# A change to a kernel

A Trainium2 kernel in Tile. Each change is traced through the code before it is run; then its result is given, and at the end why.

## The inputs

From the reference program:

~~~python
D_MODEL = 1024
BATCH = 1
SEQ = 512
DEPTH = 1
CHUNK = 64
D_MLSTM = D_MODEL // 2
D_POOL = D_MODEL - D_MLSTM
N_HEADS = 4
HEAD_DIM = D_MLSTM // N_HEADS
CONV_WIDTH = 4
POOL_WINDOWS = (2, 4, 8, 16)
N_POOL_GROUPS = len(POOL_WINDOWS)
POOL_GROUP_DIM = D_POOL // N_POOL_GROUPS
N_EXPERT_GROUPS = 4
EXPERTS_PER_GROUP = 8
N_EXPERTS = N_EXPERT_GROUPS * EXPERTS_PER_GROUP
TOP_K = 2
D_EXPERT = D_MODEL // 2
MOE_BLOCK = 128
EPS = 1e-6
COL_U = 0
COL_V = COL_U + D_MLSTM
COL_O = COL_V + D_MLSTM
COL_I = COL_O + D_MLSTM
COL_F = COL_I + N_HEADS
COL_P = COL_F + N_HEADS
IN_COLS = COL_P + D_POOL
DEPTH_2 = 2
N_A = DEPTH_2 // 2
N_B = DEPTH_2 - N_A
CHUNK_2 = 128
D_GATE = D_MODEL
N_GROUPS = 8
GROUP_DIM = D_GATE // N_GROUPS
N_HEADS_2 = 8
HEAD_DIM_2 = 64
V_DIM = 2 * HEAD_DIM_2
QK_WIDTH = N_HEADS_2 * 2 * HEAD_DIM_2
V_WIDTH = N_HEADS_2 * V_DIM
Q_BLOCK = 128
D_FF = int(math.ceil(8 * D_MODEL / 3 / 256) * 256)
_drawn_inputs = setup_inputs
def setup_inputs(seed=0):
    out = dict(first_inputs(seed))
    for name, value in second_inputs(seed + 1).items():
        if name != "x":
            out[name + "_2"] = value
    return out
def setup_inputs(seed=0):
    import zlib
    import numpy as np
    out = dict(_drawn_inputs(seed))
    spreads = {}
    factors = {'b_igate': 200.0,
     'b_router_group': 3.08,
     'b_router_expert': 2.745,
     'b_norm_2': 3.422,
     'b_lambda_2': 5.873,
     'b_subln_2': 3.441}
    for name, (base, spread) in spreads.items():
        noise = np.random.default_rng([zlib.crc32(name.encode()), seed]).standard_normal(out[name].shape)
        drawn = base * np.exp(spread * noise) if base else spread * noise
        out[name] = jnp.asarray(drawn.astype(out[name].dtype))
    for name, factor in factors.items():
        out[name] = (out[name] * factor).astype(out[name].dtype)
    return out
~~~

## The kernel

This version passes the check below. Parts that the changes do not touch are left out, as marked.

~~~python
import math
from contextlib import ExitStack
import numpy as np
import concourse.bass as bass
import concourse.bacc as bacc
import concourse.tile as tile
from concourse import mybir
from concourse.bass_utils import run_bass_kernel_spmd
F32 = mybir.dt.float32
F32R = mybir.dt.float32r
I32 = mybir.dt.int32
AF = mybir.ActivationFunctionType
OP = mybir.AluOpType
AX = mybir.AxisListType
S = 512
D = 1024
NT = 4
# ... lines 18 to 57 left out
def _consts():
    p = np.arange(128)
    parts = {
        "ident": np.eye(128),
# ... lines 62 to 96 left out
def layout(a):
# ... lines 98 to 139 left out
    for p in range(4):
        c = slice(p * 256, p * 256 + 256)
# ... lines 142 to 179 left out
class Stream:
    PAIRS = (("w0", "w1"), ("w2", "w3"))
    def __init__(self, K, order):
        self.K, self.order = K, order
        self.loaded = self.split = self.next = self.free = 0
# ... lines 185 to 188 left out
    def fill(self):
# ... lines 190 to 192 left out
        while self.loaded < self.stop:
# ... lines 194 to 198 left out
            t = self.K.sb(f"r{self.rturn}", [128, 2048])
            self.rturn += 1
            self.K.nc.sync.dma_start(t[:, :n], ap)
            self.raw[i] = t
            self.loaded += 1
    def _split(self, i, later=False):
        ap, n, kind, _, gain = self.order[i]
        K = self.K
# ... lines 207 to 209 left out
        hi, lo = K.sb(h, [128, 2048], F32R), K.sb(l, [128, 2048], F32R)
        raw = self.raw.pop(i)
        def piece(c, g):
            if g is None:
                K.act(hi[:, c], raw[:, c])
                K.tt(lo[:, c], raw[:, c], hi[:, c], OP.subtract)
            else:
                K.act(hi[:, c], raw[:, c], AF.Copy, scale=g)
                K.stt(lo[:, c], raw[:, c], g, hi[:, c], OP.mult, OP.subtract)
        if gain is not None:
            m, g = n // len(gain), lambda k: K.col(*gain[k])
# ... lines 221 to 223 left out
        self.rest = [lambda k=k: piece(slice(k * m, k * m + m), g(k)) for k in range(n // m)]
# ... lines 225 to 236 left out
    def get(self, later=False):
# ... lines 238 to 240 left out
        if later:
# ... lines 242 to 244 left out
            self.pair[i] = hi, lo = [self.K.sb(t, [128, 2048], F32R) for t in (h, l)]
            raw = self.raw.pop(i)
            self.K.act(hi[:, :n], raw[:, :n])
            self.rest = [lambda: self.K.tt(lo[:, :n], raw[:, :n], hi[:, :n], OP.subtract), lambda: self.done.add(i)]
            self.split = i + 1
# ... lines 250 to 252 left out
    def run(self, i=-1):
        while self.split < len(self.order):
            j, kind = self.split, self.order[self.split][2]
# ... lines 256 to 258 left out
            self.split += 1
        self.fill()
class Ring:
    PLACES = ("t0", "t1", "r1", "w2", "w3", "r0", "w0", "w1", "r2", "r3", "t2", "t3", ("a8", "a9"), ("a10", "a11"), ("a6", "a7"))
    def __init__(self, K):
        self.K, self.order, self.loaded, self.used, self.at, self.tiles = K, [], 0, 0, {}, {}
# ... lines 265 to 270 left out
    def fill(self, most=1000):
        K = self.K
        while self.loaded < min(most, len(self.order), self.used + len(self.PLACES)):
# ... lines 274 to 276 left out
            if p >= 30:
                src = K.ap["we"][FIRST[p - 30] * 6 + c]
            else:
                if p not in self.at:
                    self.at[p] = K.nc.sync.value_load(K.ordi[0:1, p:p + 1], min_val=0, max_val=6 * (NE - 1))
                src = K.ap["we"][bass.ds(self.at[p] + c, 1)].rearrange("o p c -> (o p) c")
            if isinstance(tags, str):
                t = K.sb(tags, [128, 2048])
                K.nc.sync.dma_start(t, src)
                self.tiles[i] = [t[:, k * 512:(k + 1) * 512] for k in range(4)]
            else:
                self.tiles[i] = []
                for h, tag in enumerate(tags):
                    t = K.sb(tag, [128, 1024])
                    K.nc.sync.dma_start(t, src[:, h * 1024:(h + 1) * 1024])
# ... lines 292 to 298 left out
class Pair:
    def __init__(self, *banks):
        self.banks = banks
    def __getitem__(self, i):
        return self.banks[i[1]][(i[0],) + tuple(i[2:])]
class Kern:
    def __init__(self, ctx, tc, ap, where):
        self.tc, self.nc, self.ap, self.where = tc, tc.nc, ap, where
        self.pool = ctx.enter_context(tc.tile_pool(name="sb", bufs=1))
        self.pp = ctx.enter_context(tc.tile_pool(name="ps", bufs=1, space=bass.MemoryType.PSUM))
        self.dr = ctx.enter_context(tc.tile_pool(name="dr", bufs=1, space=bass.MemoryType.DRAM))
# ... lines 310 to 314 left out
    def sb(self, tag, shape, dtype=F32, bufs=1):
        self.uid += 1
        return self.pool.tile(shape, dtype, name=f"{tag}_{self.uid}", tag=tag, bufs=bufs)
    def ps(self, i):
        return Pair(*[self.bank(2 + 2 * i + k) for k in range(2)])
    def bank(self, i):
        self.uid += 1
        return self.pp.tile([128, 512], F32, name=f"q{i}_{self.uid}", tag=f"q{i}", bufs=1)
    def banks4(self, i=None):
# ... lines 324 to 330 left out
        return [a[:, 0], a[:, 1], self.bank(0), self.bank(1)]
    def mm(self, out, l, r, start, stop):
        self.nc.tensor.matmul(out, lhsT=l, rhs=r, start=start, stop=stop)
    def mm3(self, out, l, r, start, stop):
        (lh, ll), (rh, rl) = l, r
        self.mm(out, lh, rh, start, False)
        self.mm(out, lh, rl, False, False)
        self.mm(out, ll, rh, False, stop)
    def act(self, out, in_, f=AF.Copy, **kw):
        return self.nc.scalar.activation(out, in_, f, **kw)
    def tt(self, out, a, b, op):
        return self.nc.vector.tensor_tensor(out=out, in0=a, in1=b, op=op)
# ... lines 343 to 354 left out
    def slot(self, i, shape, dtype=F32):
        return self.sb(f"a{i}", shape, dtype)
    def bc(self, ap, o, n):
        return bass.AP(tensor=ap.tensor, offset=ap.offset + o, ap=[[0, 128], [1, n]])
    def const(self, name):
        o, n = COFF[name]
        return self.cst[:, o:o + n]
# ... lines 362 to 383 left out
    def bcast_cols(self, out, cols, n):
        for i in range(n):
            self.nc.tensor.transpose(out[:, i * 128:(i + 1) * 128], cols[:, i:i + 1].to_broadcast([128, 128]),
                                     self.const("ident"))
    def stats_add(self, x, dt, tag="sqacc", scale=1.0):
# ... lines 389 to 391 left out
        else:
            t = self.sb("sqt", [128, S], bufs=2)
            self.act(t, x, AF.Square, scale=scale)
            self.tt(self.sq[tag], self.sq[tag], t, OP.add)
    def sums(self, out, tag="sqacc"):
        for t in range(NT):
            self.mm(out[:, t:t + 1], self.sq[tag][:, t * 128:(t + 1) * 128], self.const("ones")[:, :1], True, True)
    def rstd(self, bank, tag="sqacc"):
        self.sums(bank, tag)
        ms = self.sb("ms", [128, NT])
        self.ts(ms, bank[:, :NT], 1.0 / D, EPS, OP.mult, OP.add)
        return self.rsqrt(ms, NT, "rs")
    def rstd_last(self, b1, b2, between=lambda: None):
        for i, (q, b) in enumerate(((0, b1), (DT - 1, b2))):
            for t in range(NT):
                self.mm(b[:, t:t + 1], self.sq[q][:, t * 128:(t + 1) * 128], self.const("ones")[:, :1], True, True)
            if i == 0:
                m1 = self.sb("rf1", [128, NT])
                self.ts(m1, b[:, :NT], 1.0 / D, EPS, OP.mult, OP.add)
        between()
        ms = self.sb("ms", [128, NT])
        self.stt(ms, b2[:, :NT], 1.0 / D, m1, OP.mult, OP.add)
        return self.rsqrt(ms, NT, "rs")
    def square(self, d):
        t = self.sb("sqacc", [128, S]) if d == 0 else self.slot(9 + d % 4, [128, S]) if d % 4 in (1, 2) else self.sb("sqt", [128, S], bufs=2)
        self.act(t, self.xT[:, d], AF.Square)
# ... lines 418 to 422 left out
    def spread(self, bank, y):
        self.bcast_cols(bank, y, NT)
        r = self.sb("rstdB", [128, S])
        self.act(r, bank)
        return r
    def factor(self, f, at=None, rcol=None):
        half = self.half
        at = at or FACTOR_AT
        def steps():
# ... lines 432 to 435 left out
            bank = lambda: self.bank(0) if half == 0 else self.ps(0)[:, 0]
            y = self.rstd(bank())
# ... lines 438 to 441 left out
            f["r"] = self.spread(bank(), y)
        self.bg.append(steps())
    def split(self, hi, lo, x):
        self.act(hi, x)
        self.tt(lo, x, hi, OP.subtract)
# ... lines 447 to 460 left out
    def group(self, specs, acts, banks, weights_stationary=True, start=True, stop=True, done=None, ahead=None):
        for ci, kts in enumerate(specs):
# ... lines 463 to 468 left out
            for u, (i, o) in enumerate(units):
# ... lines 470 to 476 left out
                if weights_stationary:
                    c = slice(i * 512 + o * 128, i * 512 + o * 128 + 128)
                    self.mm3(banks[o], (wh[:, c], wl[:, c]), acts[kt], st, sp)
                else:
                    c, r = slice(o * 128, o * 128 + 128), slice(i * 512, i * 512 + 512)
# ... lines 482 to 485 left out
    def order(self):
        o = []
        def w(name, nraw=4, gain=None):
            k, i = self.where[name]
            o.append((self.ap[k][i], 2048 if k == "w2" else 1024, "split", nraw, gain))
        for j in range(8):
            o.append((self.ap["wa"][j], 932, "split", 2, None))
# ... lines 493 to 531 left out
    def load(self):
        nc, ap = self.nc, self.ap
        c1 = self.sb("E", [1, D], bufs=2)
# ... lines 535 to 541 left out
        self.xT = self.sb("xT", [128, DT, S])
        for q in range(4):
            nc.sync.dma_start(self.xT[:, 2 * q:2 * q + 2].rearrange("p a t -> p (a t)"), ap["x"][:, q * 1024:(q + 1) * 1024])
        self.ws = Stream(self, self.order())
        self.ada_n = [0, 0]
        self.ada_t = [self.sb(f"r{2 + i}", [128, 2, D]) for i in range(2)]
        self.ada_fill(2)
        self.ws.stop = 1
        self.ws.fill()
        self.ada_fill()
        self.ws.stop = self.ws.hold = self.wide
        self.ws.fill()
        self.small = self.sb("small", [128, NSMALL])
        self.gb = self.sb("gb", [4, 2])
        nc.gpsimd.dma_start(self.gb, ap["gb"])
        self.rbias = self.sb("rbias", [128, 36])
        nc.gpsimd.dma_start(self.rbias, self.bc(ap["rows"], 0, 36))
        self.rc = self.sb("rc", [1, 96 + NOVER])
        nc.gpsimd.dma_start(self.rc, ap["rconsts"])
        self.mod = self.sb("mod", [128, 48])
        self.fa = self.sb("fa", [128, 8])
    def ada_buf(self, k):
        return self.ada_t[k % 4 // 2][:, k % 2]
    def ada_fill(self, most=48):
        done, k = self.ada_n
        while k < min(most, 48, done + 4):
            self.nc.sync.dma_start(self.ada_buf(k), self.ap["w_ada"][k])
            k += 1
# ... lines 570 to 579 stand in the diff
    def tmp(self):
        return self.sb("ht", [128, S], bufs=2)
    def mixer(self):
        nc = self.nc
        xT = self.xT
        one = self.slot(0, [1, 128])
        nc.vector.memset(one, 1.0)
        self.crow = self.sb("E", [128, D], bufs=2)
        b = self.ps(0)
        for i in range(2):
            self.mm(b[:, i], one, self.c1[:, i * 512:(i + 1) * 512], True, True)
        for dt in range(DT):
            t = self.sq[dt] = self.slot(4 + dt, [128, S])
            self.act(t, xT[:, dt], AF.Square)
            if dt >= 6:
                i = dt - 6
                self.act(self.crow[:, i * 512:(i + 1) * 512], b[:, i])
            if dt > 1:
                self.tt(self.sq[dt % 2], self.sq[dt % 2], t, OP.add)
        self.sq[DT - 1] = self.sq[1]
        self.tt(self.fa, self.col("final_g", 0, 8), self.col("a_norm_2", 0, 8), OP.mult)
# ... lines 601 to 609 left out
        y = self.rstd_last(self.bank(0), self.bank(1), lambda: self.modulation(self.mod[:, 0:1]))
# ... lines 611 to 620 left out
        rB0 = self.bank(0)
        self.bcast_cols(rB0, y, NT)
        xrt = [self.slot(i, [128, 2, S]) for i in range(4)]
        xr = [xrt[j // 2][:, j % 2] for j in range(DT)]
        self.tt(xr[0], xT[:, 0], rB0, OP.mult)
# ... lines 626 to 628 left out
        for j in range(1, DT):
            if j < 2:
                self.tt(xr[j], xT[:, j], rB, OP.mult)
            else:
                nc.gpsimd.tensor_tensor(out=xr[j], in0=xT[:, j], in1=rB, op=OP.mult)
# ... lines 634 to 636 left out
            kw = dict(scale=A1[:, j:j + 1], bias=self.mod[:, 8 + j:9 + j])
            t = self.tmp()
            self.act(hl[j][0], xr[j], AF.Identity, **kw)
            self.act(t, xr[j], AF.Identity, **kw)
            return t
        t = operand(0)
        self.tt(hl[0][1], t, hl[0][0], OP.subtract)
        acc(1)
        scales(1)
        t = operand(1)
        for j in range(DT):
            wh, wl = w
            if 1 <= j < 6:
                scales(j + 2)
            if j < 7:
                w = self.ws.get()
                self.tt(hl[j + 1][1], t, hl[j + 1][0], OP.subtract)
            if j == 0:
                scales(j + 2)
            if j < 6:
# ... lines 657 to 663 stand in the diff
            xh, xl = hl[j]
            for i in range(3) if j == 0 else (None,):
                for o in (4, 5, 6, 7, 0, 1, 2, 3):
                    c = slice(o * 128, o * 128 + 128) if o < 4 else slice(512, 548) if o == 4 else slice(548 + (o - 5) * 128, 676 + (o - 5) * 128)
                    out = banks[o][:36] if o == 4 else banks[o]
                    if j:
                        self.mm3(out, (wh[:, c], wl[:, c]), hl[j], False, j == 7)
                    else:
                        self.mm(out, (wh, wh, wl)[i][:, c], (xh, xl, xh)[i], i == 0, False)
        gs = self.sb("gs", [36, S])
        self.act(gs, banks[4][:36])
        pr = [self.slot(10 + i, [128, 2, S]) for i in range(2)]
        praw, pw = [pr[0][:, 0], pr[0][:, 1], pr[1][:, 0]], pr[1][:, 1]
        for g in range(3):
            self.act(praw[g], banks[5 + g])
        vtt = [self.slot(4 + i, [128, 2, 2, 257]) for i in range(2)]
        vT = [vtt[t // 2][:, t % 2] for t in range(NT)]
        for t in vtt:
            nc.vector.memset(t[:, :, :, 128:129], 1.0)
        uct = [self.slot(i, [128, 2, S]) for i in range(2)]
        uc = [uct[h // 2][:, h % 2] for h in range(NH)]
        plt = [self.slot(2 + i, [128, 2, S]) for i in range(2)]
# ... lines 686 to 697 left out
        def pool(g, raw):
# ... lines 699 to 710 left out
            P.tensor_tensor(out=out, in0=out, in1=raw, op=OP.subtract)
# ... lines 712 to 718 left out
            taps(1)
            next(g)
            silu(0)
            silu(1)
            tap(2)
            tap(3)
            for _ in g:
                pass
            for _ in range(17):
                yield
            taps(2)
            taps(3)
            silu(2)
            silu(3)
            for g in range(3):
                pool(g, praw[g])
        self.bg.append(side())
        vb = self.banks4(1)
        self.group(self.HALVES, hl, vb, weights_stationary=False)
        for t in range(NT):
# ... lines 739 to 744 stand in the diff
            c = slice(k * 128, k * 128 + 128)
            self.mm3(b[:, 0], (wh[:, c], wl[:, c]), hl[k], k == 0, k == 7)
        self.act(praw[0], b[:, 0])
        pool(3, praw[0])
        bp = self.sb("bp", [128, 4])
        self.tt(bp, self.col("b_pool", 0, 4), self.col("pool_scale", 0, 4), OP.mult)
        def pool_out(g, b):
            self.mm(b, self.small_w("w_pool", g * 128, 128), pooled[g], True, True)
            self.act(pooled[g], b, AF.Identity, scale=self.col("pool_scale", g), bias=bp[:, g:g + 1])
        qk = []
        def query_key(h, b):
            self.mm(b[:, 0], self.small_w("w_q", h * 128, 128), uc[h], True, True)
            self.mm(b[:, 1], self.small_w("w_k", h * 128, 128), uc[h], True, True)
            t = self.slot(6 + h, [128, 2, S])
            self.act(t[:, 0], b[:, 0], AF.Copy, scale=128.0 ** -0.5)
            self.act(t[:, 1], b[:, 1])
            qk.append((t[:, 0], t[:, 1]))
        pool_out(0, b[:, 1])
        query_key(0, self.ps(2))
        pool_out(1, self.bank(0))
        self.gate_cols()
        query_key(1, self.ps(1))
        pool_out(2, self.bank(0))
# ... lines 768 to 778 left out
        def sigmoid(o):
            if o == 0:
                t = self.slot(10, [128, 2, S])
# ... lines 782 to 786 left out
        def pooled_parts():
            yield
            pool_out(3, self.bank(6))
            for g in range(4):
# ... lines 791 to 795 left out
                self.tt(lo, pooled[g], hi, OP.subtract)
# ... lines 797 to 801 left out
        def residual(bk, g, then=None):
            def done(o):
# ... lines 804 to 806 left out
                self.stt(xT[:, d], bk[o], self.mod[:, 16 + d:17 + d], xT[:, d], OP.mult, OP.add)
# ... lines 808 to 817 left out
        self.h2t = [self.slot(i, [128, 2, S]) for i in range(4)]
        h2 = [self.h2t[dt // 2][:, dt % 2] for dt in range(DT)]
        def logits(dt):
            for i in range(2):
                self.mm(self.lT[64 * i:64 * i + 36], self.small_w("w_r", (dt + i) * 36, 36), h2[dt + i], dt == 0, dt == 6)
        def shift():
            self.lT = self.ps(0)[:, 0]
            sb = self.ps(1)
            for dt in range(DT):
                self.mm(sb[:, 0, :36], self.mod[:, 32 + dt:33 + dt].to_broadcast([128, 128]), self.small_w("w_r", dt * 36, 36), dt == 0, dt == 7)
# ... lines 828 to 845 left out
        def then(d):
# ... lines 847 to 849 left out
            if d < 7:
                self.act(h2[d], xT[:, d], AF.Copy, scale=self.G2[:, d:d + 1])
            next(sq, None)
            if d == 7:
                self.rs = self.rstd_last(self.bank(3), self.bank(4))
                self.act(h2[d], xT[:, d], AF.Copy, scale=self.G2[:, d:d + 1])
# ... lines 856 to 879 left out
        self.stt(t, t, 1.0, self.crow, OP.mult, OP.mult, accum_out=out)
# ... lines 881 to 900 left out
    def gate_rows(self, gs):
        nc = self.nc
        self.rows_t = self.sb("E", [128, 2, S], bufs=2)
        fg, a = self.rows_t[:4, 0], self.rows_t[:4, 1]
        b, c = self.sb("W", [4, S], bufs=2), self.sb("W", [4, S], bufs=2)
# ... lines 906 to 915 left out
        self.stt(a, b, -1.0, a, OP.add, OP.subtract)
# ... lines 917 to 919 left out
        self.tt(c, c, a, OP.subtract)
        self.stt(fg, fg, 0.0, c, OP.min, OP.subtract)
        nc.vector.tensor_tensor_scan(a, fg, ig, 0.0, OP.add, OP.max)
        nc.vector.memset(c, 0.0)
        for t in range(NT):
            s = slice(t * 128, t * 128 + 128)
            nc.vector.tensor_tensor_scan(b[:, s], fg[:, s], c[:, s], 0.0, OP.add, OP.add)
        self.tt(ig, ig, b, OP.subtract)
        self.bm, self.gm, self.gi = fg, a, ig
        self.tt(fg, b, a, OP.subtract)
        self.td = self.sb("totd", [4, NH, NT])
        self.tt(self.td, self.const("ident")[:4, :4].unsqueeze(2).to_broadcast([4, NH, NT]),
                b[:, 127::128].unsqueeze(1).to_broadcast([4, NH, NT]), OP.mult)
    def gate_cols(self):
        nc = self.nc
        tr = self.bank(1)
        for t in range(NT):
            s = slice(t * 128, t * 128 + 128)
            nc.tensor.transpose(tr[:, 4 * t:4 * t + 4], self.gi[:, s], self.const("ident")[:4, :4])
            nc.tensor.transpose(tr[:, 16 + 4 * t:20 + 4 * t], self.gm[:, s], self.const("ident")[:4, :4])
        self.mm(tr[:, 32:48], self.const("ones")[:4, :], self.td.rearrange("p h c -> p (h c)"), True, True)
# ... lines 941 to 950 left out
    def mlstm(self, qk, vT, uc, so, yl):
        nc = self.nc
        num, bms = [None] * NH, [None] * NH
        Pa, Pb = self.slot(11, [128, 2, S]), self.sb("gs", [128, 256])
# ... lines 955 to 964 left out
        def row(h):
            while any(e[0] // 4 <= h - 2 and e[2] < 3 for e in live) or (b := take(0, 1)) is None:
                yield
            t = self.bank(b)
            self.mm(t, self.const("ident")[:4, h:h + 1].to_broadcast([4, 128]), self.bm, True, True)
            yield
            r = self.sb("sqt", [128, S], bufs=2)
# ... lines 972 to 974 left out
        def unit(h, t, b):
            n, c = (t + 1) * 128, slice(t * 128, t * 128 + 128)
            sp, bm = self.bank(b), bms[h]
            for j in range(t + 1):
                r = slice(j * 128, j * 128 + 128)
                self.mm(sp[:, r], qk[h][1][:, r], qk[h][0][:, c], True, True)
            W = self.sb("W", [128, S], bufs=2)
            self.stt(W[:, c], bm[:, c], self.colx[:, t, t, h:h + 1], self.const("mneg"), OP.add, OP.add)
            yield
            for j in range(t):
                self.act(W[:, j * 128:j * 128 + 128], bm[:, c], AF.Exp, bias=self.colx[:, j, t, h:h + 1])
            self.act(W[:, c], W[:, c], AF.Exp)
            yield
            self.tt(P[t][:, :n], sp[:, :n], W[:, :n], OP.mult)
# ... lines 989 to 993 left out
            pv = self.bank(b)
            for j in range(t + 1):
                self.mm(pv[:, :129], P[t][:, j * 128:(j + 1) * 128], vT[j][:, a, 128 * i:128 * i + 129], j == 0, j == t)
            yield
            if t == 0:
                num[h] = self.slot(5 + h, [128, NT, 128]) if h else self.rows_t[:, 1].rearrange("p (t e) -> p t e", t=NT)
# ... lines 1000 to 1005 left out
        def scales(h0):
            s = slice(h0, h0 + 2)
# ... lines 1008 to 1020 left out
        def output(h):
# ... lines 1022 to 1032 left out
            b = self.bank(i)
            for t in range(NT):
                nc.tensor.transpose(b[:, t * 128:(t + 1) * 128], num[h][:, t], self.const("ident"))
# ... lines 1036 to 1043 left out
            self.tt(lo, t1, hi, OP.subtract)
# ... lines 1045 to 1086 left out
    def route(self):
# ... lines 1088 to 1094 left out
        lb = self.bank(1)
        for t in range(NT):
            self.mm(lb[:, t * 36:t * 36 + 36], lT[:, t * 128:(t + 1) * 128], self.const("halves")[:100], True, True)
        self.h2d = self.dr.tile([S, D], F32, name="h2d")
        for t in range(NT):
            bk = self.ps((1, 2, 0)[t % 3])
            for dt in range(DT):
                nc.tensor.transpose(bk[:, dt // 4, (dt % 4) * 128:(dt % 4) * 128 + 128], h2[dt][:, t * 128:(t + 1) * 128],
                                    self.const("ident"))
            ht = self.slot(4 + t, [128, D])
            for i in range(2):
                self.act(ht[:, i * 512:(i + 1) * 512], bk[:, i], AF.Copy, scale=rs[:, t:t + 1])
            nc.sync.dma_start(self.h2d[t * 128:(t + 1) * 128], ht)
        self.xg = [self.slot(i, [128, D]) for i in range(2)]
# ... lines 1109 to 1139 left out
        for t in range(NT):
            self.mm(cb[:32, 0, 0:32], self.const("ones")[:, :32], Af[:, 2, t], t == 0, t == NT - 1)
        for t in range(NT):
            self.mm(cb[:32, 0, 32:33], Af[:, 2, t], self.const("ones")[:, :1], t == 0, t == NT - 1)
        rk = self.bank(0)
        self.mm(rk[:, :128], self.const("lower"), Af[:, 2].rearrange("p t e -> p (t e)"), True, False)
        for u in range(3):
            self.mm(rk[:, u * 32 + 32:128], self.const("ones"), Af[:, 2, u].unsqueeze(1).to_broadcast([128, 3 - u, 32]), False, u == 2)
# ... lines 1148 to 1152 left out
        self.ts(more[:, :32], self.const("ident")[:32, :32], place[:, 0:1], None, OP.mult)
        pb = cb[:, 1]
        self.mm(pb[:, 0:32], self.const("ones")[:32, :], more[:, :32], True, True)
        self.ts(more[:, 32:], self.const("places")[:32], place[:, 0:1], None, OP.is_equal)
        self.mm(cb[0:1, 0, 64:96], self.const("at6")[:32], more[:, 32:], True, True)
# ... lines 1158 to 1179 left out
        pay = self.sb("W", [128, 8, 2, NU], F32R, bufs=2)
        tab = self.bank(1)
        def onehots(blk):
# ... lines 1183 to 1186 left out
            oh = self.sb("E", [128, 8, 128], F32R, bufs=2)
# ... lines 1188 to 1191 left out
        def table(oh, out, v):
            for i in range(8):
                self.mm(out, oh[:, i], v(i // NT, i % NT), i == 0, i == 7)
# ... lines 1195 to 1200 left out
        self.tok = self.sb("tok", [128, NU])
# ... lines 1202 to 1204 left out
        def later():
            eg = self.sb("eg", [128, NT, 4])
            self.tt(eg, L[:, :, 0:4], gm.unsqueeze(2).to_broadcast([128, NT, 4]), OP.subtract)
# ... lines 1208 to 1211 left out
            self.tt(d, m2, m1, OP.subtract)
# ... lines 1213 to 1223 left out
            self.ts(self.tok, tab[:, 224:224 + NU], 1024.0, None, OP.add)
# ... lines 1225 to 1233 left out
            taken = self.sb("W", [128, 96], bufs=2)
            self.ts(taken, tab[:, 32:128], 0.0, None, OP.is_lt)
            yield
            self.mm(tab[0:1, 128:224], self.const("ones")[:, 0:1], taken, True, True)
            yield
            self.gidxo, self.sidxo = (self.sb(n, [128, 96], I32) for n in ("gidxo", "sidxo"))
            z = self.sb("W", [128, 96], bufs=2)
# ... lines 1241 to 1244 left out
            fp = self.sb("W", [1, 3, 96], bufs=2)
# ... lines 1246 to 1255 left out
            for i in range(2):
                lst = self.sb("E", [1, m, 96], bufs=2)
# ... lines 1258 to 1275 left out
    def scatter(self, y, idx):
        self.nc.gpsimd.indirect_dma_start(out=self.y2[:, :], out_offset=bass.IndirectOffsetOnAxis(ap=idx, axis=0),
# ... lines 1278 to 1282 left out
    def gated(self, yo, b, g):
        for i in range(2):
            self.stt(yo[:, i * 512:(i + 1) * 512], b[:, i], g, self.gf[i], OP.mult, OP.mult)
    def experts(self):
# ... lines 1287 to 1293 left out
        self.gf = [self.sb("sqt", [128, S], bufs=2) for _ in range(2)]
# ... lines 1295 to 1297 left out
        def parts(n):
            u = UNITS[n]
            return [slice(128 * i // len(u), 128 * (i + 1) // len(u)) for i in range(len(u))]
        def x_t(n):
            b = self.ps(1)
            x = self.xg[n % 2]
            for k in range(8):
                nc.tensor.transpose(b[:, k // 4, (k % 4) * 128:(k % 4) * 128 + 128], x[:, k * 128:(k + 1) * 128], self.const("ident"))
            t = XT[n] = self.slot(2, [128, D])
            self.turned(t, b)
        def products(n, out, lhs, first, last):
            c = parts(n)
            ts = self.ring.get(len(c))
            for i in range(4):
                for t, p in zip(ts, c):
                    self.mm(out[p], lhs[:, i * 128 + p.start:i * 128 + p.stop], t[i], first and i == 0, last and i == 3)
# ... lines 1314 to 1317 left out
        def act_t(n):
            b = self.bank(0)
            a = ACT[n]
            for k in range(4):
                nc.tensor.transpose(b[:, k * 128:k * 128 + 128], a[:, k * 128:(k + 1) * 128], self.const("ident"))
            t = ACT[n] = self.sb("gs", [128, 512])
            self.act(t, b)
        def down(n, between=None):
            t = ACT.pop(n)
            b = self.ps(2)
            yo = self.slot((5, 3)[n % 2], [128, D])
            i = UCOL[UNITS[n][0]]
            for g in range(2):
                products(n, b[:, g], t, True, True)
                self.tt(yo[:, g * 512:(g + 1) * 512], b[:, g], self.gf[g], OP.mult)
                if g == 0 and between:
                    between()
            if n < NU - 1:
                self.scatter(yo, self.sidx[:, i:i + 1])
            return yo
        def gate(n, banks):
            sg = self.slot(4, [128, 2, 512])
# ... lines 1340 to 1344 left out
        late = self.route_later()
        next(late)
        for n in range(NU - 1):
            banks = self.ps(0)
            gu(n, 0, banks)
            if n == 0:
                next(late)
            elif n > 1:
                act_t(n - 1)
            if n + 2 < NU:
                self.gather(n + 2)
            gu(n, 1, banks)
            if n > 1:
                next(late, None)
            gate(n, banks)
            x_t(n + 1)
            if n == 0:
                act_t(0)
                down(0)
            elif n > 1:
                down(n - 1)
# ... lines 1366 to 1391 stand in the diff
    def overflow(self):
        nc, tc = self.nc, self.tc
        _, (n,) = nc.values_load_multi_w_load_instructions(self.over[0:1, 0:1], min_val=0, max_val=NOVER)
        with tc.For_i(0, n, 1) as i:
            pr = self.sb("opr", [1, 2], I32)
            nc.vector.tensor_copy(pr[:, 0:1], self.over[0:1, bass.ds(i + 1, 1)])
            nc.vector.tensor_copy(pr[:, 1:2], self.over[0:1, bass.ds(i + 1 + NOVER, 1)])
            p = nc.vector.value_load(pr[0:1, 0:1], min_val=0, max_val=95)
            e = nc.sync.value_load(pr[0:1, 1:2], min_val=0, max_val=NE - 1)
            gi = self.sb("ogi", [128, 1], I32)
            nc.vector.tensor_copy(gi, self.gidxo[:, bass.ds(p, 1)])
            tok = self.sb("otok", [128, 1])
            nc.vector.tensor_copy(tok, gi)
            ga = self.sb("oga", [128, 1])
            nc.vector.tensor_copy(ga, self.gates[:, bass.ds(p + NU, 1)])
            x = self.slot(10, [128, D])
            nc.vector.memset(x, 0.0)
            nc.gpsimd.indirect_dma_start(out=x, out_offset=None, in_=self.h2d[:, :],
                                         in_offset=bass.IndirectOffsetOnAxis(ap=gi[:, 0:1], axis=0),
                                         bounds_check=S - 1, oob_is_err=False)
            b = self.ps(1)
            for k in range(8):
                nc.tensor.transpose(b[:, k // 4, (k % 4) * 128:(k % 4) * 128 + 128], x[:, k * 128:(k + 1) * 128], self.const("ident"))
            xt = self.slot(11, [128, D])
            self.turned(xt, b)
            def weights(c):
                src = self.ap["we"][bass.ds(e * 6 + c, 1)].rearrange("o p c -> (o p) c")
                ks = []
                for h in range(2):
                    w = self.slot((0, 1, 8, 9)[2 * (c % 2) + h], [128, 1024])
# ... lines 1422 to 1425 left out
            for c in range(4):
                w = weights(c)
                for k in range(4):
                    kk = 4 * (c // 2) + k
                    self.mm(gub[:, c % 2], xt[:, kk * 128:kk * 128 + 128], w[k], kk == 0, kk == 7)
            sg = self.slot(6, [128, 2, 512])
            self.act(sg[:, 0], gub[:, 0], AF.Silu)
            self.tt(sg[:, 1], sg[:, 0], gub[:, 1], OP.mult)
            b = self.bank(0)
            for k in range(4):
                nc.tensor.transpose(b[:, k * 128:k * 128 + 128], sg[:, 1, k * 128:(k + 1) * 128], self.const("ident"))
            at = self.slot(7, [128, 512])
            self.act(at, b)
            yb = self.ps(2)
            for g in range(2):
                w = weights(4 + g)
                for k in range(4):
                    self.mm(yb[:, g], at[:, k * 128:k * 128 + 128], w[k], k == 0, k == 3)
            yo, hot = self.slot(10, [128, D]), self.slot(11, [128, S])
            self.gated(yo, yb, ga)
            self.onehot(hot, tok)
            for d in range(DT):
                b = self.bank(4 + d % 2)
# ... lines 1449 to 1476 stand in the diff
        nc = self.nc
        self.ws.lazy = True
        xT = self.xT
        wsp, bsp = self.slot(8, [128, 8, 128]), self.slot(9, [128, D])
        nc.gpsimd.dma_start(wsp.rearrange("p g t -> p (g t)"), self.ap["wsp"])
        nc.gpsimd.dma_start(bsp, self.bc(self.ap["rows"], 36, D))
        rcol = self.sb("rcol", [128, NT])
        f = {}
        def factors():
            for _ in range(21):
                yield
                if self.late:
                    self.late.pop(0)()
            b = self.ps(2)
            r1 = self.sb("rf1", [128, NT])
            nc.vector.tensor_copy(r1, self.rstd(b[:, 0]))
            self.sums(b[:, 1], "gs")
            ms = self.sb("ms", [128, NT])
            self.stt(ms, b[:, 1, :NT], 1.0 / D, r1, OP.mult, OP.mult)
            self.tt(ms, ms, r1, OP.mult)
# ... lines 1497 to 1500 left out
        def ahead(t):
# ... lines 1502 to 1505 left out
            if t == NT - 2:
                for dt in range(DT):
                    self.late.append(lambda d=dt: self.stats_add(xT[:, d], d))
                    self.late.append(lambda d=dt: self.stats_add(xT[:, d], d, "gs", scale=self.col("final_g", d)))
                self.bg.append(factors())
        def residual():
            for dt in range(DT):
                yield
                yield
                self.stt(xT[:, dt], xT[:, dt], self.col("final_g", dt), f["r1B"], OP.mult, OP.mult)
        v = [self.slot(t, [128, D]) for t in range(NT)]
# ... lines 1517 to 1533 left out
        for t in range(NT):
            self.ts(v[t], v[t], mv[:, t, 0:1], y[:, t:t + 1], OP.subtract, OP.mult)
        zt = [self.slot(4 + i, [128, 2, S]) for i in range(4)]
        z = [zt[d // 2][:, d % 2] for d in range(DT)]
        zl = [None] * 8
        def gates(o, bk, g):
            while "rB" not in f:
                yield
            t = self.tmp() if o < 2 else self.sb("W", [128, S], bufs=2)
# ... lines 1543 to 1549 left out
            a = self.slot((8, 9, 10, 11, 0, 1, 2, 3)[4 * g + o], [128, 2, S], F32R)
# ... lines 1551 to 1554 left out
            self.tt(lo, t, hi, OP.subtract)
        def spreads():
# ... lines 1557 to 1561 left out
            f["r1B"] = self.sb("sqt", [128, S], bufs=2)
# ... lines 1563 to 1566 left out
            for g in range(8):
                b = self.bank(g % 2)
                for t in range(NT):
                    self.mm(b[:, t * 128:(t + 1) * 128], v[t][:, g * 128:(g + 1) * 128], wsp[:, g], True, True)
# ... lines 1571 to 1585 left out
    def residual_stage(self, specs, acts, gain=None, last=True, plain=False):
        hl = self.tpairs() if gain is not None or plain else None
        for g in range(2):
            bk = self.banks4()
            def done(o, bk=bk, g=g):
                d = 4 * g + o
                x = self.xT[:, d]
# ... lines 1593 to 1602 left out
                if plain:
                    self.tt(lo, x, hi, OP.subtract)
                else:
                    self.stt(lo, x, gain(d), hi, OP.mult, OP.subtract)
            self.group(specs, acts, bk, done=done)
            if last and hl is not None:
                for d in range(4 * g, 4 * g + 4):
                    self.late.append(lambda d=d: self.stats_add(self.xT[:, d], d))
# ... lines 1611 to 1613 left out
    def ffn(self, l, hl, gain=None, plain=False):
# ... lines 1615 to 1617 left out
        for s, n in enumerate(FSL):
            aa = [self.slot(j, [128, 2, S], F32R) for j in range(n)]
            al = [(a[:, 0], a[:, 1]) for a in aa]
            for q in range(n // 2):
                bk, T = self.banks4(), {}
                def done(o, bk=bk, T=T, q=q):
                    while "r" not in f:
                        yield
                    t = self.tmp() if o < 2 else self.sb("W", [128, S], bufs=2)
# ... lines 1627 to 1637 left out
                    self.tt(lo, g, hi, OP.subtract)
# ... lines 1639 to 1644 left out
    def attention(self, hl):
# ... lines 1646 to 1652 left out
        kt = [self.slot(i, [128, 2, S]) for i in range(4)]
        qt = [self.slot(4 + i, [128, 2, S]) for i in range(4)]
        kT = [kt[h // 2][:, h % 2] for h in range(8)]
        qT = [qt[h // 2][:, h % 2] for h in range(8)]
        v = [self.slot(8 + t, [128, D]) for t in range(NT)]
# ... lines 1658 to 1662 left out
        def lambdas():
# ... lines 1664 to 1670 left out
            self.tt(l1, ls[:, 1:2], ls[:, 0:1], OP.subtract)
# ... lines 1672 to 1675 left out
        for j, (n, p) in enumerate(self.QKV):
            bk = self.banks4(0 if j else None)
            if n == "qk":
# ... lines 1679 to 1688 left out
                if p == 0:
                    self.drain()
                    b = self.bank(1)
                    self.mm(b[:, 0:1], self.const("ones")[0:1, :], l1, True, True)
# ... lines 1693 to 1699 left out
            for u, (k, t) in enumerate([(k, t) for k in range(4) for t in range(NT)] + [(k, t) for t in range(NT) for k in range(4, 8)]):
                if u % 2:
                    self.ws.tick()
                c, r = slice(t * 128, t * 128 + 128), slice(k * 256, k * 256 + 256)
# ... lines 1704 to 1712 left out
        for g in range(2):
            bk = self.banks4(0)
            def done(o, bk=bk, g=g):
                x = self.xT[:, 4 * g + o]
# ... lines 1717 to 1721 left out
    def heads(self, qT, kT, v, nlam, sg, ol):
# ... lines 1723 to 1726 left out
        Ea, Eb, Ec = self.sb("E", [128, 2, S], bufs=2), self.sb("E", [128, 2 * S], bufs=2), self.sb("gs", [128, 2, 256])
# ... lines 1728 to 1730 left out
        def softmax(k):
# ... lines 1732 to 1734 left out
            for i in range(2):
                r = slice(64 * i, 64 * i + 64)
                self.mm(sp[:, i, :n], qT[h][r, t * 128:(t + 1) * 128], kT[h][r, :n], True, True)
# ... lines 1738 to 1753 left out
            tp = self.bank(0)
            for j in range(t + 1):
                nc.tensor.transpose(tp[:, j * 128:(j + 1) * 128], E[t][:, 0, j * 128:(j + 1) * 128], self.const("ident"))
# ... lines 1757 to 1761 left out
        def norm(h, y):
            b = self.bank(1)
# ... lines 1764 to 1766 left out
            a = self.slot(h // 2 + 4 * (h % 2), [128, 2, S], F32R)
            ol[h] = (a[:, 0], a[:, 1])
            self.split(*ol[h], t)
        def tail(h):
# ... lines 1771 to 1773 left out
            av = self.bank(1)
            for j in range(NT):
                self.mm(av[:, j * 128:], v[j][:, h * 128:(h + 1) * 128], aTb[h % 2][:, j, j * 128:], j == 0, j == NT - 1)
# ... lines 1777 to 1779 left out
            sq = self.sb("sqt", [128, S], bufs=2)
# ... lines 1781 to 1784 left out
            b = self.bank(1)
            for j in range(NT):
                self.mm(b[:, j:j + 1], sq[:, j * 128:(j + 1) * 128], self.const("ones")[:, :1], True, True)
# ... lines 1788 to 1799 left out
        while k < 32 or live or tails:
# ... lines 1801 to 1811 left out
            if k < 32 and clock >= started + ATT_PACE and k // 4 < self.ready[0] and (k == 0 or at[k - 1] >= 2) and (k < 4 or at[k - 4] >= 7):
                if k % 4 == 0:
                    Lh[k // 4] = self.sb("W", [128, S], bufs=2)
# ... lines 1815 to 1821 left out
            if tails:
                try:
                    next(tails[0])
                except StopIteration:
                    tails.pop(0)
            clock += 1
            yield
    def finish(self):
        nc = self.nc
        self.drain()
        y = self.rstd_last(*[self.bank(i) for i in ((1, 0) if self.half else (2, 3))])
        rB = self.bank(1 if self.half else 2)
        self.bcast_cols(rB, y, NT)
        for dt in range(DT):
            o = self.slot(dt, [128, S])
            self.stt(o, self.xT[:, dt], self.col("final_norm_2", dt), rB, OP.mult, OP.mult)
            (nc.sync if dt % 2 else nc.scalar).dma_start(self.ap["out"][dt], o)
def build(nc, ap, where):
    with tile.TileContext(nc) as tc, ExitStack() as ctx:
        K = Kern(ctx, tc, ap, where)
        K.load()
# ... lines 1843 to 1848 stand in the diff
        K.ffn(1, hl)
        K.finish()
def program(arrs, where):
    nc = bacc.Bacc("TRN2", target_bir_lowering=False, num_devices=1)
    ap = {}
    for n, v in arrs.items():
        ap[n] = nc.dram_tensor(f"in_{n}", v.shape, mybir.dt.from_np(v.dtype), kind="ExternalInput").ap()
    ap["out"] = nc.dram_tensor("out_0_dram", (DT, 128, S), F32, kind="ExternalOutput").ap()
    build(nc, ap, where)
    return nc
def kernel(**inputs):
    arrs, where = layout({k: np.asarray(v) for k, v in inputs.items()})
    nc = program(arrs, where)
    r = run_bass_kernel_spmd(nc, [{f"in_{n}": v for n, v in arrs.items()}], core_ids=[0])
    out = r.results[0]["out_0_dram"]
    return np.ascontiguousarray(out.reshape(D, S).T).reshape(1, S, D)
~~~

## The check

Each version is built for the chip and then run in the instruction-level simulator with its race detector on. The run must end, and the outputs must be finite and agree with the reference within bounds. A version can fail by a data race, a semaphore race, a deadlock, NaN or inf, wrong values, a read of memory that it has not written, or a refusal by the build. The simulator fills memory that was never written with NaN and refuses most reads of bytes that still belong to an earlier tile. Tile gives a tile its slot at its first write; tiles of one tag take their slots in the order in which the code first writes them, while other ready work may be reordered; a deadlock over slots is found when the kernel is built.

## Change 1, to the kernel above

~~~diff
--- before.py
+++ after.py
@@ -570,10 +570,8 @@
         self.ada_n[1] = k
     def clear(self):
         self.y2 = self.dr.tile([2 * S, D], F32, name="y2")
-        z = self.slot(9, [128, D])
-        self.nc.gpsimd.memset(z, 0.0)
         for i in range(8):
-            self.nc.gpsimd.dma_start(self.y2[i * 128:(i + 1) * 128], z)
+            self.nc.scalar.dma_start(self.y2[i * 128:(i + 1) * 128], self.zero)
     def load_late(self):
         self.nc.sync.dma_start(self.cst[:, 256:], self.ap["consts"][:, 256:])
         self.nc.sync.dma_start(self.small, self.ap["small"])
@@ -657,7 +655,8 @@
                 t = operand(j + 2)
             if j == 3:
                 self.load_late()
-                self.clear()
+                self.zero = self.slot(9, [128, D])
+                nc.gpsimd.memset(self.zero, 0.0)
             if j == 7:
                 self.ws.ahead = 1
                 self.ws.run()
@@ -739,6 +738,7 @@
             v = vb[t].rearrange("p (a b e) -> p a b e", a=2, b=2)
             for i in range(2):
                 self.act(vT[t][:, :, 129 * i:129 * i + 128], v[:, :, i])
+        self.clear()
         wh, wl = self.ws.get()
         b = self.ps(0)
         for k in range(8):
@@ -1366,26 +1366,37 @@
         n = NU - 1
         act_t(n - 1)
         down(n - 1)
-        self.overflow()
         i = UCOL[UNITS[n][0]]
-        self.hot = self.sb("W", [128, S], bufs=2)
-        self.onehot(self.hot, self.tok[:, i:i + 1])
+        hot = self.sb("W", [128, S], bufs=2)
+        self.onehot(hot, self.tok[:, i:i + 1])
         banks = self.ps(0)
         gu(n, 0, banks)
         gu(n, 1, banks)
         gate(n, banks)
-        self.ya = [[self.slot((8, 9, 10, 11, 6, 7, 0, 1)[2 * t + k], [128, D]) for k in range(2)] for t in range(NT)]
+        ya = [[self.slot((8, 9, 10, 11, 6, 7, 0, 1)[2 * t + k], [128, D]) for k in range(2)] for t in range(NT)]
         for t in range(NT):
             if t % 2 == 0:
                 self.ws.stop = self.wide + 1 + t // 2
                 self.ws.fill()
             for k in range(2):
-                nc.sync.dma_start(self.ya[t][k], self.y2[k * S + t * 128:k * S + (t + 1) * 128])
+                nc.sync.dma_start(ya[t][k], self.y2[k * S + t * 128:k * S + (t + 1) * 128])
         act_t(n)
         def split():
             self.ws.hold = len(self.ws.order)
             self.ws.run()
-        self.yo = down(n, split)
+        yo = down(n, split)
+        for t in range(NT):
+            c = slice(t * 128, (t + 1) * 128)
+            b = Pair(*[self.bank(i) for i in ((0, 1), (6, 7))[t % 2]])
+            for a in range(2):
+                y, y2 = (ya[t][k][:, a * 512:a * 512 + 512] for k in range(2))
+                self.tt(y, y, y2, OP.add)
+                for i in range(4):
+                    k = slice(a * 512 + i * 128, a * 512 + i * 128 + 128)
+                    self.mm(b[:, a, i * 128:i * 128 + 128], ya[t][0][:, k], self.const("ident"), True, False)
+                    self.mm(b[:, a, i * 128:i * 128 + 128], yo[:, k], hot[:, c], False, True)
+                x = self.xT[:, 4 * a:4 * a + 4, c]
+                self.tt(x, b[:, a].rearrange("p (b t) -> p b t", b=4), x, OP.add)
     def onehot(self, out, tok):
         for t in range(NT):
             self.ts(out[:, t * 128:(t + 1) * 128], self.const("slots"), tok, -128.0 * t, OP.subtract, OP.is_equal)
@@ -1449,28 +1460,16 @@
                 self.mm(b, yo[:, d * 128:(d + 1) * 128], hot, True, True)
                 self.tt(self.xT[:, d], b, self.xT[:, d], OP.add)
     def combine(self):
-        nc = self.nc
-        ya = self.ya
         self.ws.stop = len(self.ws.order)
         ht = [self.sb(f"t{i}", [128, 2, 2, S], F32R) for i in range(4)]
         hl = [(ht[d // 2][:, d % 2, 0], ht[d // 2][:, d % 2, 1]) for d in range(DT)]
         def tile(t):
             c = slice(t * 128, (t + 1) * 128)
-            b = Pair(*[self.bank(i) for i in ((0, 1), (6, 7))[t % 2]])
-            xs = [self.xT[:, 4 * a:4 * a + 4, c] for a in range(2)]
-            for a in range(2):
-                y, y2 = (ya[t][k][:, a * 512:a * 512 + 512] for k in range(2))
-                self.tt(y, y, y2, OP.add)
-            for a in range(2):
-                for i in range(4):
-                    k = slice(a * 512 + i * 128, a * 512 + i * 128 + 128)
-                    self.mm(b[:, a, i * 128:i * 128 + 128], ya[t][0][:, k], self.const("ident"), True, False)
-                    self.mm(b[:, a, i * 128:i * 128 + 128], self.yo[:, k], self.hot[:, c], False, True)
-                self.tt(xs[a], b[:, a].rearrange("p (b t) -> p b t", b=4), xs[a], OP.add)
+            xs = [self.xT[:, 2 * i:2 * i + 2, c] for i in range(4)]
             for i in range(4):
-                self.act(ht[i][:, :, 0, c], xs[i // 2][:, 2 * (i % 2):2 * (i % 2) + 2])
+                self.act(ht[i][:, :, 0, c], xs[i])
             for i in range(4):
-                self.tt(ht[i][:, :, 1, c], xs[i // 2][:, 2 * (i % 2):2 * (i % 2) + 2], ht[i][:, :, 0, c], OP.subtract)
+                self.tt(ht[i][:, :, 1, c], xs[i], ht[i][:, :, 0, c], OP.subtract)
         return hl, tile
     HALVES = ([0, 1, 2, 3], [4, 5, 6, 7])
     def gmlp(self, hl, tile):
@@ -1843,6 +1842,7 @@
         K.mixer()
         K.route()
         K.experts()
+        K.overflow()
         hl = K.gmlp(*K.combine())
         hl = K.ffn(0, hl, plain=True)
         hl = K.attention(hl)
~~~

### Trace

1. Hunks in order.
   - `clear`: drops the local `z` and its memset. Eight DMAs move from the gpsimd queue to the scalar queue and read `self.zero`.
   - Mixer, `j == 3`: the `self.clear()` call is replaced by a tile on tag a9 and a gpsimd memset.
   - Mixer, after the V evacuation: `self.clear()` is called.
   - `experts`: the overflow call goes. `hot`, `ya` and `yo` become locals. The four-tile sum into `xT` is added on banks 0, 1, 6 and 7.
   - `combine`: loses that sum and keeps the hi/lo split of `xT` into t0 to t3.
   - `build`: calls `K.overflow()` after `K.experts()`.

2. Names. `self.zero` is set at `j == 3` of `for j in range(DT)`, and `clear` runs after that loop, so the attribute exists. Outside `experts`, the printed readers of `self.hot`, `self.ya` and `self.yo` were all in the old `combine` and its `tile(t)`, which no longer name them. The printed `overflow` uses its own local `hot` from `self.slot(11, [128, S])`. `combine` drops `nc` and `ya`, and its remaining body names neither. No dangling name appears in the printed lines.

3. Tag a9 from memset to last read. Earlier, `self.sq[dt] = self.slot(4 + dt, ...)` puts sq[5] on a9. Its reader `self.tt(self.sq[dt % 2], self.sq[dt % 2], t, OP.add)` comes at dt = 5, before the memset. Does another a9 tile get its first write before the eight DMAs are written? Printed a-tags between them are `pr` on a10 and a11, `vtt` on a4 and a5, `uct` on a0 and a1, and `plt` on a2 and a3. The next printed a9 user is `t = self.slot(6 + h, [128, 2, S])` with h = 3, after `clear`. It waits for the eight reads, whose only producer is a memset long issued. Lines 686 to 697, 699 to 710 and 712 to 718 are left out. The `side` generator they hold runs in this window, so an a9 scratch tile there cannot be excluded. No printed line shows one.

4. The clearing DMAs. Each moves [128, 1024] fp32 from SBUF to 128 rows of `y2`. Trip 0 writes rows 0 to 127, trip 4 writes 512 to 639, and trip 7 writes 896 to 1023, all inside `[2 * S, D]` = 1024 rows. A DMA from ACT is HWDGE, and the Trainium skill's DMA page makes only casts and accumulates exclusive to SWDGE. Source and destination are both F32, so the operation is legal there. On ACT the DMAs sit behind the V copies and before `self.act(praw[0], b[:, 0])`. Their only producer is the gpsimd memset, which does not need ACT to go past this point, so no circle forms.

5. Does the scatter still follow the clear? The writers are now scalar DMAs and the later writer is the gpsimd indirect DMA on `out=self.y2[:, :]`. The DMA page says neither queue nor engine orders two DMAs; only a completion semaphore does. `y2` is a tile of the DRAM pool, so its access history records the eight writes, and the scatter over the whole tile takes a wait on each. The `ya` loads through sync take waits on the scatters by the same history. Both pairs stay ordered across the change of queue.

6. The sum in `experts`, t = 0. `b` is banks 0 and 1. Bank 0 was last taken by `act_t(n)` and read by `self.act(t, b)`. Bank 1 was `tab`, read in the routing tail, which is written before unit n. At t = 1, banks 6 and 7 are `ps(2)`, i.e. 2+2·2 and one more. `down(n)` read both into `yo` through its two `tt` calls, so the new tiles wait on those reads. At t = 2, banks 0 and 1 return after `self.tt(x, b[:, a]...)` of t = 0, and t = 3 repeats this with 6 and 7. There is no cycle.

7. Accumulation inside one bank. For i = 0 the pair is start True then False into columns 0 to 127. For i = 1 the second start clears the bank's written-bits, but group 0 has had its last matmul by then, so its data stay. The PSUM page says bits are cleared and not data. Each pair closes before the next opens, so the sums hold. `ya[t][0]` has been added into by `self.tt(y, y, y2, OP.add)` for half `a` before that half's matmuls read it, and the halves are disjoint: 0 to 511 and 512 to 1023.

8. Operands of the add. `x` is `xT[:, 4a:4a+4, c]`, shape [128, 4, 128], and the PSUM side is rearranged to the same shape. One input is in PSUM and one in SBUF, which the engine allows. In `combine`, `xT[:, 2 * i:2 * i + 2, c]` for i = 0, 1, 3 gives d pairs 0-1, 2-3 and 6-7. The old expression `xs[i // 2][:, 2 * (i % 2):...]` gave the same pairs, so the split is unchanged.

9. Does the moved `overflow` still find its inputs? `gated` reads `self.gf`, two "sqt" tiles with bufs=2. Between `down(n)` and `overflow` the printed code writes no other "sqt" tile: the new loop makes only PSUM tiles and `combine` comes later. `tok` inside the loop is "otok", and `h2d` and `gidxo` have their own tags. `hot` takes a "W" buffer before the loop now. The tags of `self.over` and `self.gates` lie in left-out lines; nothing printed says that either is a "W" tile.

10. Slots in the loop. `weights` uses a0, a1, a8 and a9, `x` a10, `xt` a11, `sg` a6 and `at` a7. These are exactly the `ya` tags, and all `ya` reads are now written before the loop, so each slot is free after the last t = 3 matmul. Had the sums stayed in `combine`, the loop would have overwritten them; here the block moved too. `yo` on a5 or a3 is untouched.

11. The weight stream across the loop. `ws.stop` reaches `wide + 2` at t = 2, and `split` runs `ws.run()` inside `down(n)`, before the loop. Some of `run` is left out. The loop touches no r, w or t tag, so filled or split tiles survive, and no DMA before it needs a release from inside it.

12. Numerics and statistics. The loop does `self.tt(self.xT[:, d], b, self.xT[:, d], OP.add)`, and the sum also adds into `xT`, so exchanging them alters only fp32 rounding order. `combine` reads `xT` inside `gmlp`, after `overflow` in the text, so hi and lo include both contributions. `stats_add` comes later still.

13. Later a8 and a9 users: `wsp` and `bsp` in `gmlp` wait for the loop's weight tiles, which are read within the loop. Nothing circular arises. No new tag and no larger tile appears, so space does not grow.

14. Weighing. No printed line gives a fault. The riskiest new access is the late read of `self.zero` on a9, closed among printed lines by `t = self.slot(6 + h, [128, 2, S])` with h = 3 coming after `clear`. Next is the late read of `self.gf`, closed by the absence of any "sqt" tile between `down(n)` and `overflow`. What could still break it is a left-out a9 tile in `side`, which would show as a slot deadlock. The forecast is a pass.

Verdict before the run: it passes the check (chance of passing: 83 in 100).

### Result

The version passed the check. It also gave the right result on a Trainium2 chip.

## Why change 1 passed

A near version produced NaN or inf:

~~~text
NonfiniteError: y2_352 has 1024 nan elements, 0.78125%
~~~

From that version to this one (the hunks that bear on the fault; 5 others are left out):

~~~diff
--- before.py
+++ after.py
@@ -571,8 +571,6 @@
     def clear(self):
         self.y2 = self.dr.tile([2 * S, D], F32, name="y2")
-        z = self.slot(9, [128, D])
-        self.nc.gpsimd.memset(z, 0.0)
         for i in range(8):
-            self.nc.gpsimd.dma_start(self.y2[i * 128:(i + 1) * 128], z)
+            self.nc.scalar.dma_start(self.y2[i * 128:(i + 1) * 128], self.zero)
     def load_late(self):
         self.nc.sync.dma_start(self.cst[:, 256:], self.ap["consts"][:, 256:])
@@ -658,5 +656,6 @@
             if j == 3:
                 self.load_late()
-                self.y2 = self.dr.tile([2 * S, D], F32, name="y2")
+                self.zero = self.slot(9, [128, D])
+                nc.gpsimd.memset(self.zero, 0.0)
             if j == 7:
                 self.ws.ahead = 1
@@ -740,4 +739,5 @@
             for i in range(2):
                 self.act(vT[t][:, :, 129 * i:129 * i + 128], v[:, :, i])
+        self.clear()
         wh, wl = self.ws.get()
         b = self.ps(0)
~~~

The weakest point is the zeroing of `y2`. Scatters write only some rows: `if n < NU - 1:` skips the last unit, whose result enters as `yo[:, k]` times `hot[:, c]`, and the loop in `overflow` adds into `self.xT`. Yet every `ya[t][k]` load reads 128 whole rows, and `self.tt(y, y, y2, OP.add)` consumes them. A row nobody scatters to must therefore already hold zero.

The call `self.clear()` after the V copies keeps this right. It creates `self.y2` and fills it in eight DMAs of 128 rows, rows 0 to 1023, from `self.zero`, which a gpsimd memset wrote at `j == 3`. Scatters and loads use the same tile, so Tile's tracking orders them across queues.

The near version only allocated `y2` at `j == 3`; no printed line called `clear`. Its message counts 1024 NaN as 0.78125%, so the total is 131072 elements, 128 by 1024, the size of one load's slice; 1024 NaN fits one row of it. Likely that row's token went to the last unit or to overflow; the message does not say. The checker's statement that unwritten memory is NaN decides it, with the code showing the missing writer.

In the kernel before the change, `self.clear()` at `j == 3` gave the same protection. Both versions passed.

The trace in hindsight. The forecast was right. Steps 2 and 4 decided it: `clear` is still called, after `self.zero` exists, and its eight DMAs cover rows 0 to 1023; step 5 orders them before the scatters. One aside is false: step 10 says that with the sums left in `combine` the loop "would have overwritten" the `ya` tiles. Tile releases a slot only after all accesses to its tile, so the loop's tiles would have waited for those reads, a slot question for the build and not an overwrite. The trace never states why the zeros are needed, namely that some rows of `y2` receive no scatter. Step 3 left open an a9 tile in the unprinted lines of `side`, and step 9 the tags of `self.over` and `self.gates`; the pass shows no build deadlock and no failure from either in this version. Steps 6 and 11 also lean on left-out routing and `run` lines. The chip result settles that the run there was right.

To carry over. When a change moves the zeroing of a scatter target, check that the zeroing is still called, covers every row later read, and precedes the scatters, since rows no scatter names depend on it alone.
